# A change to a kernel

A Trainium2 kernel in Tile. Each change is traced through the code before it is run; then its result is given, and at the end why.

## The inputs

From the reference program:

~~~python
D_MODEL = 1024
BATCH = 1
SEQ = 512
DEPTH = 1
GRID_W = 64
CTX_LEN = 256
EPS = 1e-6
NA_HEADS = 8
HEAD_DIM = 64
NA_WIDTH = NA_HEADS * HEAD_DIM
NA_ROWS = 8
NA_COLS = 16
ROPE_THETA = 10000.0
SSD_HEADS = 8
SSD_HEAD_DIM = 64
SSD_WIDTH = SSD_HEADS * SSD_HEAD_DIM
SSD_GROUPS = 2
SSD_STATE = 128
SSD_CONV = 3
SSD_CHUNK = 128
GN = SSD_GROUPS * SSD_STATE
XBC_WIDTH = SSD_WIDTH + 2 * GN
MIX_WIDTH = NA_WIDTH + SSD_WIDTH
IN_WIDTH = 3 * NA_WIDTH + SSD_WIDTH + XBC_WIDTH + 2 * SSD_HEADS
D_FF = 2816
FFN_CONV = 3
N_MIXERS = 2
ATT_Q_HEADS = 16
ATT_KV_HEADS = 4
ATT_GROUP = ATT_Q_HEADS // ATT_KV_HEADS
ATT_HEAD_DIM = 64
WINDOW = 128
ATT_BLOCK = 128
REL_BUCKETS = 32
REL_MAX_DIST = 128
RET_HEADS = 4
RET_QK_DIM = D_MODEL // RET_HEADS
RET_V_DIM = 2 * RET_QK_DIM
RET_CHUNK = 128
ROPE_BASE = 10000.0
FFN_HIDDEN = -(-8 * D_MODEL // (3 * 256)) * 256
_drawn_inputs = setup_inputs
def setup_inputs(seed=0):
    out = dict(first_inputs(seed))
    for name, value in second_inputs(seed + 1).items():
        if name != "x":
            out[name + "_2"] = value
    return out
def setup_inputs(seed=0):
    import zlib
    import numpy as np
    out = dict(_drawn_inputs(seed))
    spreads = {}
    factors = {'ctx': 17.372,
     'rpb': 7.085,
     'ssd_conv_b': 8.0,
     'ssd_d': 8.0,
     'ffn_conv_b': 8.0,
     'att_sink_2': 8.0,
     'mix_norm_pre_2': 4.493,
     'mix_norm_post_2': 3.291,
     'ffn_norm_pre_2': 3.019,
     'ffn_norm_post_2': 4.415,
     'c_ctx': 5.075}
    for name, (base, spread) in spreads.items():
        noise = np.random.default_rng([zlib.crc32(name.encode()), seed]).standard_normal(out[name].shape)
        drawn = base * np.exp(spread * noise) if base else spread * noise
        out[name] = __import__('jax').numpy.asarray(drawn.astype(out[name].dtype))
    for name, factor in factors.items():
        out[name] = (out[name] * factor).astype(out[name].dtype)
    return out
~~~

## The kernel

This version passes the check below. Parts that the changes do not touch are left out, as marked.

~~~python
import os
from contextlib import ExitStack
import itertools
import numpy as np
import concourse.bass as bass
from concourse import mybir
from concourse._compat import with_exitstack
from concourse.masks import make_identity
F32 = mybir.dt.float32
F32R = mybir.dt.float32r
AF = mybir.ActivationFunctionType
ALU = mybir.AluOpType
PSUM = bass.MemoryType.PSUM
D = 1024
S = 512
LC = 256
NF = 22
NEG = -1e30
HEAD_SCALE = 0.125
COL_C, COL_CC, COL_C2 = 0, 8, 16
COL_N1, COL_N2, COL_MP, COL_FP = 24, 32, 40, 48
COL_B = 56
COL_B2 = 88
COL_CW, COL_CB = 120, 144
COL_FW, COL_FB = 152, 218
N_COLS = 256
ROW_G1, ROW_G2, ROW_G1_2, ROW_G2_2, ROW_MPOST, ROW_FPOST, ROW_FINAL, ROW_MISC = range(8)
BK0 = (0, 8, 24, 32)
BTYPE = (0, 1, 1, 2)
@with_exitstack
def tile_hybrid_then_windowed_gqa(ctx, tc, A, out, dbg=None):
    nc = tc.nc
    cp = ctx.enter_context(tc.tile_pool(name="cp", bufs=1))
    wp = ctx.enter_context(tc.tile_pool(name="wp", bufs=2))
    hp_ = ctx.enter_context(tc.tile_pool(name="hp", bufs=1))
    ctr = [0]
    def nm(base):
        ctr[0] += 1
        return f"{base}{ctr[0]}"
    def slots(pool, tag, bufs):
        def f(dt=F32, n=512):
            return pool.tile([128, n], dt, tag=tag, name=nm(tag), bufs=bufs)
        return f
    def H():
        return [hp_.tile([128, 8, S], F32R, tag=t, name=nm(t)) for t in ("hh", "hl")]
    SM, SS = slots(cp, "sm", 24), slots(cp, "ss", 3)
    ADA = slots(wp, "ada", 2)
    WH, WL = slots(wp, "wh", 4), slots(wp, "wl", 4)
    pp_ = ctx.enter_context(tc.tile_pool(name="ps", bufs=1, space=PSUM, reuse_waits="tile"))
    banks = [slots(pp_, f"bank{i}", 1) for i in range(8)]
    pst = {}
    def psum(**roles):
        for r, ids in roles.items():
            ring = itertools.cycle(ids)
            pst[r] = lambda ring=ring: banks[next(ring)]()
    PA = lambda: pst["pa"]()
    PT = lambda: pst["pt"]()
    PS = lambda: pst["s"]()
    PO = lambda: pst["po"]()
    psum(pa=(0, 1, 2, 3), pt=(4, 5), po=(6, 7))
    def CT(n, dt=F32, base="c"):
        k = nm(base)
        return cp.tile([128, n], dt, tag=k, name=k)
    mm = nc.tensor.matmul
    tr = nc.tensor.transpose
    act = nc.scalar.activation
    V = nc.vector
    GP = nc.gpsimd
    def mm3(o, lh, ll, rh, rl, start, stop):
        mm(o, lh, rh, start=start, stop=False)
        mm(o, lh, rl, start=False, stop=False)
        mm(o, ll, rh, start=False, stop=stop)
    jobs = []
    XB = [(2048, 256), (2560, 128), (2816, 128)]
# ... lines 75 to 85 left out
        for hp in range(4):
# ... lines 87 to 97 left out
    def fetch(i):
        src, k0, nk, pieces = plan[i]
        raw = wp.tile([128, 1024], F32, tag="wr", name=nm("wr"), bufs=3)
        c0, n = pieces[0]
        if n == D:
            home = A[src][128 * k0:128 * k0 + 128, :]
        elif n == 128:
            home = A[src + "_tiles"][c0 // 128]
        else:
            home = A[f"{src}_{c0}"][k0 // nk]
        nc.sync.dma_start(out=raw, in_=home)
        raws.append(raw)
    def load_w(src, k0, nk, pieces, room=None):
        i = taken[0]
        assert plan[i] == (src, k0, nk, pieces), (plan[i], src, k0, nk, pieces)
# ... lines 113 to 123 left out
        hi, lo = WH(F32R, 1024), WL(F32R, 1024)
# ... lines 125 to 130 left out
    a1 = mix.enter_context(tc.tile_pool(name="a1", bufs=1))
    first = ExitStack()
    p1 = first.enter_context(tc.tile_pool(name="p1", bufs=1, side="right"))
    SA, HC, SB, SN, ST = slots(a1, "a", 8), slots(a1, "hc", 8), slots(p1, "b", 13), slots(p1, "n", 9), slots(p1, "t", 3)
    SR, KL = slots(p1, "r", 3), slots(p1, "kl", 2)
    SC, SP, SEL = slots(p1, "sc", 2), slots(p1, "sp", 2), slots(p1, "sel", 2)
# ... lines 137 to 146 left out
    def ada1(j):
        def load(t, a):
            nc.sync.dma_start(out=t, in_=A["ada1"][j, :, a:a + t.shape[1]])
            return t
        a, b, c = load(ADA(n=1024), 0), load(SN(), 1024), load(SN(), 1536)
        return [a[:, 256 * k:256 * k + 256] for k in range(4)] + [t[:, 256 * k:256 * k + 256] for t in (b, c) for k in range(2)]
# ... lines 153 to 161 left out
    V.tensor_scalar(onesr, ident, 0.0, 1.0, op0=ALU.mult, op1=ALU.add)
# ... lines 163 to 169 left out
    def rstd_of(ss, n):
        ms = SM(n=2)
        V.tensor_scalar(ms[:, 0:1], ss, 1.0 / n, 1e-6, op0=ALU.mult, op1=ALU.add)
        GP.tensor_tensor(ms[:, 1:2], ms[:, 0:1], mhalf, op=ALU.pow)
        return ms[:, 1:2]
    def stats(halves, junk):
        ss = SM(n=4)
        for a in range(2):
            act(junk(), halves[a], AF.Square, accum_out=ss[:, a:a + 1])
        V.tensor_add(ss[:, 2:3], ss[:, 0:1], ss[:, 1:2])
        return rstd_of(ss[:, 2:3], D)
    def gemv(src, c0, ci):
        acc = wp.tile([128, 1024], F32, tag="acc", name=nm("acc"), bufs=1)
        for k in range(8):
            raw = ADA(n=1024)
            nc.sync.dma_start(out=raw, in_=src[128 * k:128 * k + 128, c0:c0 + D])
            if k == 0:
                V.tensor_scalar(acc, raw, csil[:, ci + k:ci + k + 1], None, op0=ALU.mult)
            else:
                V.scalar_tensor_tensor(acc, raw, csil[:, ci + k:ci + k + 1], acc, op0=ALU.mult, op1=ALU.add)
            yield
        return acc
    def halved(acc):
        hi, lo = WH(F32R, 1024), WL(F32R, 1024)
        act(hi, acc, AF.Copy)
        V.tensor_sub(lo, acc, hi)
        return hi, lo
    def sum_rows(p, parts, a):
        for t in parts:
            mm(p, onesr, t[:, a:a + 512], start=t is parts[0], stop=t is parts[1])
    def gemv_cols(acc, bank):
        parts, cols, junk = halved(acc), SS(n=20), ADA(n=1024)
        for a in range(0, D, 512):
            p = bank()
            sum_rows(p, parts, a)
            for f in range(4):
                o = 128 * f
                V.tensor_tensor_reduce(junk[:, a + o:a + o + 128], p[:, o:o + 128], ident, 1.0, 0.0, ALU.mult, ALU.add,
                                       cols[:, a // 128 + f:a // 128 + f + 1])
        return cols[:, 0:8]
    def brow(r, c0=0, n=D):
        return A["rows"][r:r + 1, c0:c0 + n].broadcast_to([128, n])
    def mod_job(o, src, c_sh, c_sc, ci, b_sh, b_sc, w, bank):
        acc = yield from gemv(src, c_sh, ci)
        V.tensor_add(o[:, 0:8], gemv_cols(acc, bank), col[:, b_sh:b_sh + 8])
        acc = yield from gemv(src, c_sc, ci)
        V.scalar_tensor_tensor(o[:, 8:16], gemv_cols(acc, bank), 1.0, col[:, b_sc:b_sc + 8], op0=ALU.add, op1=ALU.add)
        V.tensor_mul(o[:, 8:16], o[:, 8:16], col[:, w:w + 8])
    def gate_job(g, src, c0, ci, rb, rw, bank):
        acc = yield from gemv(src, c0, ci)
        b = ADA(n=1024)
        nc.sync.dma_start(out=b, in_=brow(rb))
        parts = halved(acc)
# ... lines 223 to 230 left out
    def step_jobs():
        while jobs:
            try:
                next(jobs[0])
                return
            except StopIteration:
                jobs.pop(0)
    def finish_jobs():
        while jobs:
            step_jobs()
# ... lines 241 to 243 left out
    def normed(rows):
        n, ss = len(rows), SS(n=20)
        for i, t in enumerate(rows):
            act(SR(), t[0], AF.Square, accum_out=ss[:, i:i + 1])
            V.tensor_tensor_reduce(SR(), t[1], t[1], 1.0, 0.0, ALU.mult, ALU.add, ss[:, n + i:n + i + 1])
        r = ss[:, 2 * n:3 * n]
        V.tensor_add(r, ss[:, 0:n], ss[:, n:2 * n])
        V.tensor_scalar(r, r, 1.0 / D, 1e-6, op0=ALU.mult, op1=ALU.add)
        GP.tensor_tensor(ss[:, 3 * n:4 * n], r, mhalf.to_broadcast([128, n]), op=ALU.pow)
        for a in range(2):
            for i, t in enumerate(rows):
                V.tensor_scalar(t[a], t[a], ss[:, 3 * n + i:3 * n + i + 1], None, op0=ALU.mult)
# ... lines 256 to 259 left out
    def gemv2(j):
        pm = PO()
        for k in range(8):
            g = slice(32 * (k % 4), 32 * (k % 4) + 32)
            mm(pm[g, 0:256], cs32[:, k, :], adas[j][k], start=k < 4, stop=k >= 4)
        return pm
    def columns(j, pm):
        row, sums = ST(), SM(n=4)
        V.tensor_copy(row[:, 0:256], pm[:, 0:256])
        for q in range(2):
            tr(pm[:, 256 + 128 * q:384 + 128 * q], row[:, 128 * q:128 * q + 128], ident)
        V.tensor_reduce(sums.rearrange("p (q v) -> p q v", q=2),
                        pm[:, 256:512].rearrange("p (q g v) -> p q v g", q=2, g=4)[:, :, 0:2, :],
                        axis=mybir.AxisListType.X, op=ALU.add)
        V.tensor_scalar(m1[:, 0, j, :], sums[:, 0:2], cb1[:, j:j + 1], col[:, COL_N1 + j:COL_N1 + j + 1],
                        op0=ALU.add, op1=ALU.mult)
        V.tensor_scalar(m1[:, 1, j, :], sums[:, 2:4], col[:, COL_B + j:COL_B + j + 1], None, op0=ALU.add)
    def features(rows, j, v, hi, lo, n):
        px, full = PT(), ST()
        for tb, r in enumerate(rows):
            tr(px[:, 128 * tb:128 * tb + 128], r[j // 4][:, 128 * (j % 4):128 * (j % 4) + 128], ident)
        sb = dict(scale=m1[:, 0, j, v:v + 1], bias=m1[:, 1, j, v:v + 1])
        act(full[:, :n], px[:, :n], AF.Identity, **sb)
        V.tensor_copy(hi, full[:, :n])
        V.tensor_sub(lo, full[:, :n], hi)
    def ctx_features(j):
        t = HC(F32R)
        features(cx, j, 1, t[:, 0:256], t[:, 256:512], LC)
        hch.append(t[:, 0:256])
        hcl.append(t[:, 256:512])
    normed(xh[0:2]); normed(xh[2:4])
    columns(0, gemv2(0))
    ps = [PA() for _ in range(4)]
    w2 = None
    for j in range(8):
        hi, lo = hTh[j], hTl[j]
# ... lines 296 to 304 left out
        for i in range(4):
            cs = slice(128 * i, 128 * i + 128)
            mm3(ps[i], w2[0][:, j % 2, cs], w2[1][:, j % 2, cs], hi, lo, j == 0, j == 7)
        if j == 4:
            cx = [[SN(), SN()] for _ in range(2)]
            for tb in range(2):
                for a in range(2):
                    nc.sync.dma_start(out=cx[tb][a], in_=A["ctx"][128 * tb:128 * tb + 128, 512 * a:512 * a + 512])
            normed(cx)
        if j > 4:
# ... lines 315 to 317 left out
    def conv_silu(p, n, ft, dst):
        w = [col[:, COL_CW + 8 * t + ft:COL_CW + 8 * t + ft + 1] for t in range(3)]
        act(dst, p[:, :n], AF.Identity, scale=w[1], bias=col[:, COL_CB + ft:COL_CB + ft + 1])
        V.scalar_tensor_tensor(dst[:, 1:n], p[:, 0:n - 1], w[0], dst[:, 1:n], op0=ALU.mult, op1=ALU.add)
        V.scalar_tensor_tensor(dst[:, 0:n - 1], p[:, 1:n], w[2], dst[:, 0:n - 1], op0=ALU.mult, op1=ALU.add)
        act(dst, dst, AF.Silu)
    def wide_tile(W, c0, hh, hl, n=S, w=None):
        wh, wl = w or load_w(W, 0, 8, [(c0, 128)])
        p = PA()
        for k in range(8):
            mm3(p[:, :n], wh[:, k, :], wl[:, k, :], hh[k][:, :n], hl[k][:, :n], k == 0, k == 7)
        return p, (wh, wl)
# ... lines 330 to 333 left out
    if dbg:
        dbg("hT0", hTh[0].bitcast(F32))
        dbg("xbc0", xbc[0])
    psum(pa=(6, 7, 0), s=(1, 2), pt=(4, 5), po=(3,))
    tri, cosT, sinT = (a1.tile([128, 512], F32, tag=t, name=t) for t in ("tri", "cosT", "sinT"))
    for t, c0 in ((tri, 0), (cosT, 512), (sinT, 1024)):
        nc.sync.dma_start(out=t, in_=A["consts"][:, c0:c0 + 512])
    Tf, Tb, Uf, Ub = (tri[:, 128 * i:128 * i + 128] for i in range(4))
    grp = CT(12, base="grp")
    nc.sync.dma_start(out=grp, in_=A["consts"][:, 1536:1548])
    misc = CT(64, base="misc")
    nc.sync.dma_start(out=misc, in_=brow(ROW_MISC, 512, 64))
    g1, mod2 = a1.tile([128, D], F32, tag="g1", name="g1"), CT(16, base="mod")
    jobs.append(gate_job(g1, A["ada_w"], 2048, COL_C, ROW_G1, None, PS))
    jobs.append(mod_job(mod2, A["ada_w"], 3072, 4096, COL_C, COL_B + 16, COL_B + 24, COL_N2, PS))
    dtw, dtwr = SC()[:, 0:128], SC(F32R)[:, 0:256]
    nc.sync.dma_start(out=dtw, in_=A["w_dt"])
    dk, dw = dtwr.rearrange("p (k s n) -> p k s n", k=8, s=2), dtw.rearrange("p (k n) -> p k n", k=8)
    V.tensor_copy(dk[:, :, 0, :], dw)
    V.tensor_sub(dk[:, :, 1, :], dw, dk[:, :, 0, :])
    p, p2 = PA(), PA()
    for q, hh, hl, n in ((p, hTh, hTl, S), (p2, hch, hcl, LC)):
        for k in range(8):
            mm(q[0:32, :n], dtwr[:, 32 * k:32 * k + 32], hh[k], start=k == 0, stop=False)
            mm(q[0:16, :n], dtwr[:, 32 * k:32 * k + 16], hl[k], start=False, stop=k == 7)
    dta, dtb, pick16 = ST(), ST(), SS(n=20)[:, 0:16]
    V.tensor_add(pick16[0:32, :], ident[0:32, 0:16], ident[0:32, 16:32])
    V.tensor_copy(dta[0:32, :], p[0:32, :])
    V.tensor_copy(dtb[0:32, :256], p2[0:32, :256])
    p = PT()
    for c in range(6):
        src = dta[0:32, 128 * c:128 * c + 128] if c < 4 else dtb[0:32, 128 * (c - 4):128 * (c - 4) + 128]
        mm(p[:, 16 * c:16 * c + 16], src, pick16[0:32, :], start=True, stop=True)
    dts = SP()
    raw, s_, q, u = (dts[:, 96 * i:96 * i + 96] for i in range(4))
    ea = dts[:, 384:400]
    V.tensor_tensor(raw.rearrange("p (c d) -> p c d", c=6), p[:, :96].rearrange("p (c d) -> p c d", c=6),
                    misc[:, None, 0:16].to_broadcast([128, 6, 16]), op=ALU.add)
    act(u, raw, AF.Abs)
    V.tensor_scalar(ea, misc[:, 16:32], -1.0, None, op0=ALU.mult)
    act(dts[:, 288:400], dts[:, 288:400], AF.Exp, scale=-1.0)
    V.tensor_scalar(s_, u, 2.0, None, op0=ALU.add)
    V.reciprocal(s_, s_)
    V.tensor_mul(s_, s_, u)
    V.tensor_mul(u, s_, s_)
    V.tensor_scalar(q, u, 1.0 / 19, None, op0=ALU.mult)
    for d in (17, 15, 13, 11, 9, 7, 5, 3):
        V.scalar_tensor_tensor(q, q, 1.0 / d, u, op0=ALU.add, op1=ALU.mult)
    V.scalar_tensor_tensor(q, q, 1.0, s_, op0=ALU.add, op1=ALU.mult)
    V.tensor_scalar(raw, raw, 0.0, None, op0=ALU.max)
    dt = CT(96, base="dtv")
    V.scalar_tensor_tensor(dt, q, 2.0, raw, op0=ALU.mult, op1=ALU.add)
    dA = CT(96, base="dA")
    V.scalar_tensor_tensor(dA.rearrange("p (c d) -> p c d", c=6), dt.rearrange("p (c d) -> p c d", c=6), -1.0,
                           ea[:, None, :].to_broadcast([128, 6, 16]), op0=ALU.mult, op1=ALU.mult)
    dA4 = dA.rearrange("p (c d h) -> p c d h", c=6, d=2)
    dt4 = dt.rearrange("p (c d h) -> p c d h", c=6, d=2)
# ... lines 391 to 394 left out
    for ft in xbc_order:
# ... lines 396 to 400 left out
        if ft < 6:
            p, _ = wide_tile(None, 0, hch, hcl, LC, w=w)
            if len(xbcc) % 2 == 0:
                tcx = SN()
            dst = tcx[:, 256 * (len(xbcc) % 2):256 * (len(xbcc) % 2) + 256]
            conv_silu(p, LC, ft, dst)
# ... lines 407 to 409 left out
    pe = PT()
    mm(pe[:, 0:32].rearrange("p (c h) -> p c h", c=4), Tf, dA4[:, 0:4, 0, :], start=True, stop=True)
    mm(pe[:, 32:64].rearrange("p (c h) -> p c h", c=4), Tb, dA4[:, 0:4, 1, :], start=True, stop=True)
    for a, U, d, c_far, c_near in ((64, Uf, 0, 5, 4), (112, Ub, 1, 4, 5)):
        mm(pe[:, a:a + 32].rearrange("p (c h) -> p c h", c=4), U, dA4[:, 0:4, d, :], start=True, stop=True)
        mm(pe[:, a + 8 * c_far:a + 8 * c_far + 8], U, dA4[:, c_far, d, :], start=True, stop=True)
        mm(pe[:, a + 8 * c_near:a + 8 * c_near + 8], U, dA4[:, c_near, d, :], start=True, stop=False)
        mm(pe[:, a + 8 * c_near:a + 8 * c_near + 8], ones, dA4[:, c_far, d, :], start=False, stop=True)
    mm(pe[:, 160:224], ones, dA[:, 0:64], start=True, stop=True)
    ex = CT(224, base="ex")
    act(ex, pe[:, :224], AF.Exp)
# ... lines 421 to 424 left out
    for d in range(2):
        V.tensor_mul(wv[:, d], ex[:, 64 + 48 * d:112 + 48 * d].rearrange("p (c h) -> p c h", c=6), dt4[:, :, d, :])
    both = ST()
    for g in range(2):
        src = pe[:, 0:64].rearrange("p (a h) -> p a h", h=8)[:, :, 4 * g:4 * g + 4]
        for i in range(4):
            V.tensor_scalar(both[:, 128 * g + 32 * i:128 * g + 32 * i + 32].rearrange("p (a e) -> p a e", e=4), src,
                            1.0 if i < 2 else -1.0, None, op0=ALU.mult)
    p = PT()
    for g in range(2):
        tr(p[:, 128 * g:128 * g + 128], both[:, 128 * g:128 * g + 128], ident)
    left, right, t = CT(256, F32R, base="lf"), [SA(F32R), SA(F32R)], ST()
    four = lambda t, r: t[r, :].rearrange("p (e i) -> p e i", e=4)
    top, second, low, last = slice(0, 64), slice(32, 64), slice(64, 128), slice(96, 128)
    mask = lambda r: grp[r, 0:4, None].to_broadcast([r.stop - r.start, 4, 128])
    for g in range(2):
        gs = slice(128 * g, 128 * g + 128)
        wide_cum = lambda r: p[r, None, gs].to_broadcast([r.stop - r.start, 4, 128])
        act(left[top, gs], ones[top, :], AF.Copy)
        V.tensor_copy(left[low, gs], p[low, gs])
        V.tensor_sub(left[last, gs], p[last, gs], left[last, gs])
        V.tensor_tensor(four(right[g], top), wide_cum(top), mask(top), op=ALU.mult)
        V.tensor_tensor(four(t, second), wide_cum(second), four(right[g], second), op=ALU.subtract)
        V.tensor_tensor(four(right[g], second), four(t, second), mask(second), op=ALU.mult)
        act(four(right[g], low), mask(low), AF.Copy)
    hd = lambda t, h: t.rearrange("p (h d) -> p h d", h=h)
    xc, bc = [], SN()
    for c in range(2):
        cs = slice(128 * c, 128 * c + 128)
        p = PT()
        for f in range(4):
            tr(p[:, 128 * f:128 * f + 128], xbcc[f][:, cs], ident)
        t = SN()
        act(t, p, AF.Copy)
        xc.append(t)
# ... lines 460 to 466 left out
    for d in range(2):
        ws = []
        for c in range(2):
            t = ST()
            V.tensor_tensor(hd(t, 8), hd(xc[c], 8), wv[:, d, 4 + c, :, None].to_broadcast([128, 8, 64]), op=ALU.mult)
            ws.append(t)
        p = PT()
        for g in range(2):
            for c in range(2):
                mm(p[:, 256 * g:256 * g + 256], bc[:, 256 * c + 128 * g:256 * c + 128 * g + 128],
                   ws[c][:, 256 * g:256 * g + 256], start=c == 0, stop=c == 1)
        h = SN()
        act(h, p, AF.Copy)
        h0.append(h)
# ... lines 481 to 484 left out
    def ssd(g):
        gh = slice(4 * g, 4 * g + 4)
        xn = []
        for c2 in range(2):
            p = PT()
            for i in range(2):
                for f in range(2):
                    c = 2 * c2 + i
                    tr(p[:, 256 * i + 128 * f:256 * i + 128 * f + 128],
                       xbc[2 * g + f][:, 128 * c:128 * c + 128], ident)
            t = SN()
            act(t, p, AF.Copy)
            xn += [t[:, 0:256], t[:, 256:512]]
        p = PT()
        for c in range(4):
            tr(p[:, 128 * c:128 * c + 128], xbc[4 + g][:, 128 * c:128 * c + 128], ident)
        bn = SN()
        V.tensor_copy(bn, p)
        hin = [[None] * 4 for _ in range(2)]
        for d in range(2):
            hin[d][3 * d] = h0[d][:, 256 * g:256 * g + 256]
        for i in range(3):
            w, p, h2 = ST(), PT(), SN()
            for d in range(2):
                c = (i, 3 - i)[d]
                cs = slice(256 * d, 256 * d + 256)
                V.tensor_tensor(hd(w[:, cs], 4), hd(xn[c], 4), wv[:, d, c, gh, None].to_broadcast([128, 4, 64]),
                                 op=ALU.mult)
                mm(p[:, cs], bn[:, 128 * c:128 * c + 128], w[:, cs], start=True, stop=True)
                V.tensor_tensor(hd(h2[:, cs], 4), hd(hin[d][c], 4), tot[:, c, d, gh, None].to_broadcast([128, 4, 64]),
                                op=ALU.mult)
                hin[d][(i + 1, 2 - i)[d]] = h2[:, cs]
            V.tensor_add(h2, p, h2)
        for c in range(4):
            tk = slice(128 * c, 128 * c + 128)
            seg = []
            for d in range(2):
                sel, p = SEL(F32R, 128), PS()
                act(sel, left[:, 128 * g:128 * g + 128], AF.Copy, scale=grp[:, 4 + 4 * d + c:5 + 4 * d + c])
                mm(p, sel, right[g], start=True, stop=True)
                seg.append(p)
            E = SC()
            act(E, seg[0], AF.Relu, scale=-1.0)
            V.scalar_tensor_tensor(E, seg[1], 0.0, E, op0=ALU.min, op1=ALU.subtract)
            act(E, E, AF.Exp)
            w1, w2_ = SP(), SP()
            for t, T, d in ((w1, Tf, 0), (w2_, Tb, 1)):
                GP.tensor_tensor(hd(t, 4), T[:, None, :].to_broadcast([128, 4, 128]),
                                 dt4[:, c, d, gh, None].to_broadcast([128, 4, 128]), op=ALU.mult)
            GP.tensor_tensor(w1, w1, w2_, op=ALU.add)
            p = PT()
            mm(p[:, :128], xbc[4 + g][:, tk], xbc[6 + g][:, tk], start=True, stop=True)
            V.tensor_tensor(hd(E, 4), hd(E, 4), p[:, None, :128].to_broadcast([128, 4, 128]), op=ALU.mult)
            V.tensor_mul(E, E, w1)
            if g == 0:
                ys.append(SA())
            y = ys[c][:, 256 * g:256 * g + 256]
            GP.tensor_tensor(hd(y, 4), hd(xn[c], 4),
                             misc[:, 32 + 4 * g:36 + 4 * g, None].to_broadcast([128, 4, 64]), op=ALU.mult)
            if c % 2 == 0:
                ydd = PO()
            yd = ydd[:, 256 * (c % 2):256 * (c % 2) + 256]
            for h in range(4):
                mm(yd[:, 64 * h:64 * h + 64], E[:, 128 * h:128 * h + 128], xn[c][:, 64 * h:64 * h + 64],
                   start=True, stop=True)
            V.tensor_add(y, yd, y)
            p = PS()
            for d in range(2):
                mm(p[:, 256 * d:256 * d + 256], xbc[6 + g][:, tk], hin[d][c], start=True, stop=True)
            t = ST()
            V.tensor_tensor(t.rearrange("p (d h e) -> p d h e", d=2, h=4), p.rearrange("p (d h e) -> p d h e", d=2, h=4),
                            cum[:, :, c, gh, None].to_broadcast([128, 2, 4, 64]), op=ALU.mult)
            V.tensor_add(y, y, t[:, 0:256])
            V.tensor_add(y, y, t[:, 256:512])
    yTh, yTl = [], []
    def ssd_out():
        nwrow = SR()
        nc.sync.dma_start(out=nwrow, in_=brow(ROW_MISC, 0, 512))
        ws = [load_w("w_in", 2 * kc, 2, [(1536, 512)]) for kc in range(4)]
        ps = []
        for tb in range(4):
            t = slice(128 * tb, 128 * tb + 128)
            ps.append(PA())
            for k in range(8):
                wh, wl = ws[k // 2]
                mm3(ps[tb], hTh[k][:, t], hTl[k][:, t], wh[:, k % 2, :], wl[:, k % 2, :], k == 0, k == 7)
        for c in range(4):
            y, z = ys[c], SN()
            act(z, ps[c], AF.Silu)
            V.tensor_mul(y, y, z)
            ss = SM(n=2)
            act(z, y, AF.Square, accum_out=ss[:, 0:1])
            r = rstd_of(ss[:, 0:1], 512)
            V.scalar_tensor_tensor(y, y, r, nwrow, op0=ALU.mult, op1=ALU.mult)
            if dbg:
                dbg(f"y{c}", y)
            p = PT()
            for f in range(4):
                tr(p[:, 128 * f:128 * f + 128], y[:, 128 * f:128 * f + 128], ident)
            hi, lo = [(HC, SA)[c // 2](F32R) for _ in range(2)]
            act(hi, p, AF.Copy)
            V.tensor_sub(lo, p, hi)
            yTh.append(hi)
            yTl.append(lo)
    cr = lambda t: t.rearrange("p (r c) -> p c r", r=8)
    rc = lambda t: t.rearrange("p (c r) -> p c r", r=8)
    def rope(p):
        sw, t = SR(), SR()
        for b in range(4):
            o = 32 * (b ^ 1)
            act(rc(sw[32 * b:32 * b + 32, :]), cr(p[o:o + 32, :]), AF.Copy)
        V.tensor_tensor(rc(t), cr(p), rc(cosT), op=ALU.mult)
        V.tensor_mul(sw, sw, sinT)
        GP.tensor_tensor(t, t, sw, op=ALU.add)
        return t
    def project(hp):
        kp, w = wide_tile("w_in", 512 + 128 * hp, hTh, hTl)
        kcp, _ = wide_tile(None, 0, hch, hcl, LC, w=w)
        k = rope(kp)
        kk, kl = [SB(F32R), SB(F32R)], [SB(F32R), SB(F32R)]
        kc, kcl = SB(F32R), KL(F32R)
        for i in range(2):
            own, other = slice(64 * i, 64 * i + 64), slice(64 - 64 * i, 128 - 64 * i)
            ci = slice(256 * i, 256 * i + 256)
            for o in (own, other):
                act(kk[i][o, :], k[own, :], AF.Copy)
                act(kc[o, ci], kcp[own, :LC], AF.Copy)
            V.tensor_sub(kl[i][own, :], k[own, :], kk[i][own, :])
            V.tensor_sub(kcl[own, ci], kcp[own, :LC], kc[own, ci])
            act(kl[i][other, :], kl[i][own, :], AF.Copy)
            act(kcl[other, ci], kcl[own, ci], AF.Copy)
        qp, _ = wide_tile("w_in", 128 * hp, hTh, hTl)
        q = rope(qp)
        q2 = [SB(F32R), SB(F32R)]
        for i in range(2):
            own, other = slice(64 * i, 64 * i + 64), slice(64 - 64 * i, 128 - 64 * i)
            act(q2[i][own, :], q[own, :], AF.Copy, scale=HEAD_SCALE)
            V.scalar_tensor_tensor(q2[i][other, :], q[own, :], HEAD_SCALE, q2[i][own, :].bitcast(F32),
                                   op0=ALU.mult, op1=ALU.subtract)
        vp, w = wide_tile("w_in", 1024 + 128 * hp, hTh, hTl)
        vcp, _ = wide_tile(None, 0, hch, hcl, LC, w=w)
        vT, vcT = SR(), SR()
        act(rc(vT), cr(vp), AF.Copy)
        V.tensor_copy(vcT[:, :LC], vcp[:, :LC])
        vw = []
        for b2 in range(2):
            p = PA()
            for i in range(4):
                a = 8 * BK0[2 * b2 + i // 2] + 128 * (i % 2)
                tr(p[:, 128 * i:128 * i + 128], vT[:, a:a + 128], ident)
            t = SN()
            if b2:
                V.tensor_copy(t, p)
            else:
                act(t, p, AF.Copy)
            vw += [[t[:, 0:128], t[:, 128:256]], [t[:, 256:384], t[:, 384:512]]]
        p = PA()
        for i in range(2):
            tr(p[:, 128 * i:128 * i + 128], vcT[:, 128 * i:128 * i + 128], ident)
        vcr = SN()
        V.tensor_copy(vcr[:, :256], p[:, :256])
        vc = [vcr[:, 0:128], vcr[:, 128:256]]
        return q2, kk, kl, kc, kcl, vw, vc
    atT = []
    def attend(hp, ops):
        q2, kk, kl, kc, kcl, vw, vc = ops
        an, po2 = ST(), PO()
        for i in range(2):
            h = 2 * hp + i
            b1, b2 = SN(), SN()
            nc.sync.dma_start(out=b1.rearrange("p (t k) -> p t k", t=2),
                              in_=A["bias1"][h, 0:2].rearrange("t p k -> p t k"))
            nc.sync.dma_start(out=b2[:, 0:256], in_=A["bias1"][h, 2])
            bias = (b1[:, 0:256], b1[:, 256:512], b2[:, 0:256])
            po, st = po2[:, 256 * i:256 * i + 256], SS(n=20)
            for b in range(4):
                s = PS()
                qa = q2[i][:, 128 * b:128 * b + 128]
                w, ci = slice(8 * BK0[b], 8 * BK0[b] + 256), slice(256 * i, 256 * i + 256)
                for o, hi, lo in ((slice(0, 256), kk[i][:, w], kl[i][:, w]), (slice(256, 512), kc[:, ci], kcl[:, ci])):
                    mm(s[:, o], qa, hi, start=True, stop=False)
                    mm(s[:, o], qa, lo, start=False, stop=True)
                sc = SC()
                V.tensor_tensor_reduce(sc[:, 0:256], s[:, 0:256], bias[BTYPE[b]], -1.0, 3e38, ALU.add, ALU.min,
                                       st[:, b:b + 1])
                V.tensor_tensor_reduce(sc[:, 256:512], s[:, 256:512], zeros.to_broadcast([128, 256]), -1.0,
                                       st[:, b:b + 1], ALU.add, ALU.min, st[:, 4 + b:5 + b])
                act(sc, sc, AF.Exp, scale=-1.0, bias=st[:, 4 + b:5 + b], accum_out=st[:, 8 + b:9 + b])
                pt = PT()
                for j in range(4):
                    tr(pt[:, 128 * j:128 * j + 128], sc[:, 128 * j:128 * j + 128], ident)
                P = SP()
                act(P, pt, AF.Copy)
                o = po[:, 64 * b:64 * b + 64]
                for j in range(4):
                    vsrc = vw[b][j] if j < 2 else vc[j - 2]
                    mm(o, P[:, 128 * j:128 * j + 128], vsrc[:, 64 * i:64 * i + 64], start=j == 0, stop=j == 3)
            V.reciprocal(st[:, 12:16], st[:, 8:12])
            V.tensor_tensor(an.rearrange("p (b e d) -> p b e d", b=4, e=2)[:, :, i, :], hd(po, 4),
                            st[:, 12:16, None].to_broadcast([128, 4, 64]), op=ALU.mult)
        if dbg:
            dbg(f"an{hp}", an)
        p = PT()
        for b in range(4):
            tr(p[:, 128 * b:128 * b + 128], an[:, 128 * b:128 * b + 128], ident)
        hi, lo = [(SA, HC)[hp // 2](F32R) for _ in range(2)]
        act(cr(hi), rc(p), AF.Copy)
        V.tensor_tensor(cr(lo), rc(p), cr(hi), op=ALU.subtract)
        atT.append((hi, lo))
    ssd(0)
    ops = project(0)
    ssd(1)
    for hp in range(4):
        attend(hp, ops)
        if hp < 3:
            ops = project(hp + 1)
    ssd_out()
    finish_jobs()
    first.close()
    xp = ctx.enter_context(tc.tile_pool(name="xp", bufs=1, side="right", reuse_waits="tile"))
    x = []
    for tb in range(4):
        t = xp.tile([128, D], F32, tag=f"x{tb}", name=f"x{tb}")
        nc.sync.dma_start(out=t, in_=A["x"][128 * tb:128 * tb + 128, :])
        x.append(t)
    two, third = ADA, slots(xp, "ada3", 1)
    ada_ring = itertools.cycle((two, two, third))
    ADA = lambda dt=F32, n=512: next(ada_ring)(dt, n)
    XT, GATE, XN, TM = slots(xp, "xt", 3), slots(xp, "gate", 2), slots(xp, "xn", 6), slots(xp, "tm", 2)
    junk_ = xp.tile([128, 512], F32, tag="jk", name="jk")
    JK = lambda: junk_
    psum(pa=(0, 6, 4, 5), pt=(1, 2, 3, 7))
    late = []
    def tick(n):
        for item in late:
            item[0] -= n
        while late and late[0][0] <= 0:
            late.pop(0)[1]()
    def nat_out(src, lhs, evac, ks, after=None, room=None, roomy=2):
        early = len(ks) - max(4, roomy)
        ps = [[PT(), PT()], [PT(), PT()], [PA(), PA()], [PA(), PA()]]
        def step(tb, k, w, start, stop, cols=(0, 1)):
            lh, ll = lhs(tb, k)
            for l, r in ((lh, w[0]), (lh, w[1]), (ll, w[0])):
                for a in cols:
                    mm(ps[tb][a], l, r[a], start=start and l is lh and r is w[0],
                       stop=stop and l is ll)
        def row_w(k, room=None):
            w = load_w(src, k, 1, [(0, D)], room)
            return w if room else [halves(t[:, 0, :]) for t in w]
        lead = []
        if early <= 4:
            for i, k in enumerate(ks[:early]):
                lead.append(row_w(k))
                step(0, k, lead[i], i == 0, False)
        for i, k in enumerate(ks[:early]):
            w = lead[i] if lead else row_w(k)
            for tb in range(1 if lead else 0, 4):
                step(tb, k, w, i == 0, False)
        for k in ks[early:]:
            lhs(0, k)
        last = [(k, row_w(k, room if k in ks[len(ks) - roomy:] else None)) for k in ks[early:]]
        for tb in range(4):
            for a in range(2):
                for k, w in last:
                    step(tb, k, w, False, k == ks[-1], (a,))
                    tick(0.5)
                evac(tb, a, ps[tb][a])
            if after:
                after(tb)
    def lhs_mix(tb, k):
        t = slice(128 * tb, 128 * tb + 128)
        if k < 4:
            return atT[k][0][:, t], atT[k][1][:, t]
        f = slice(128 * (k - 4), 128 * (k - 3))
        return yTh[tb][:, f], yTl[tb][:, f]
    def residual(g):
        def f(tb, a, p):
            cs = slice(512 * a, 512 * a + 512)
            t = XT()
            V.tensor_mul(t, p, g[:, cs])
            V.tensor_add(x[tb][:, cs], x[tb][:, cs], t)
        return f
    def halves(t):
        return [t[:, 0:512], t[:, 512:1024]]
    def to_hT(mod, row=None):
        h, wts = [], []
        def fill(tb):
            if tb == 0:
                h.extend(H())
                if row is not None:
                    wts.append(ADA(n=1024))
                    nc.sync.dma_start(out=wts[0], in_=brow(row))
            t = slice(128 * tb, 128 * tb + 128)
            n = [XN(), XN()]
            xs = halves(x[tb])
# ... lines 781 to 787 left out
            for a in range(2):
                GP.tensor_tensor(xw[a], xs[a], wts[0][:, 512 * a:512 * a + 512], op=ALU.mult)
            for i, src in enumerate((xs, xw)):
                for a in range(2):
                    act(JK(), src[a], AF.Square, accum_out=ss[:, 2 * i + a:2 * i + a + 1])
            V.tensor_add(ss[:, 4:6], ss[:, 0:4:2], ss[:, 1:4:2])
            V.tensor_scalar(ss[:, 4:6], ss[:, 4:6], 1.0 / D, None, op0=ALU.mult)
            V.tensor_scalar(ss[:, 6:7], ss[:, 4:5], 1e-6, None, op0=ALU.add)
            V.scalar_tensor_tensor(ss[:, 7:8], ss[:, 6:7], 1e-6, ss[:, 5:6], op0=ALU.mult, op1=ALU.add)
            r = SM(n=2)
            GP.tensor_tensor(r, ss[:, 6:8], mhalf.to_broadcast([128, 2]), op=ALU.pow)
            act(n[1], xw[1], AF.Copy, scale=r[:, 1:2])
            V.tensor_scalar(n[0], xw[0], r[:, 1:2], None, op0=ALU.mult)
            late.append([7 if tb == 0 else 5, lambda: turn(n, t)])
            for a in range(2):
                act(xs[a], xw[a], AF.Copy, scale=r[:, 0:1])
        def turn(n, t):
            for a in range(2):
# ... lines 806 to 808 left out
                for i in range(4):
                    k = 4 * a + i
                    act(full[:, 128 * i:128 * i + 128], p[:, 128 * i:128 * i + 128], AF.Identity,
                        scale=mod[:, 8 + k:9 + k], bias=mod[:, k:k + 1])
                hh, hl = (u[:, 4 * a:4 * a + 4, t] for u in h)
                f = full.rearrange("p (k n) -> p k n", k=4)
# ... lines 815 to 818 left out
    wo = mix.enter_context(tc.tile_pool(name="wo", bufs=1))
# ... lines 820 to 823 left out
    def wide(W, hh, hl, cols, use):
        ps, ws = [], []
        for half in range(2):
            t = slice(256 * half, 256 * half + 256)
            for i in range(4):
                if half == 0:
# ... lines 830 to 834 left out
                if half:
                    use(i, ps[i])
                else:
                    tick(2 if i < 3 else 99)
        for i in range(4, len(cols)):
            p, _ = wide_tile(W, cols[i], [hh[:, k, :] for k in range(8)], [hl[:, k, :] for k in range(8)])
            use(i, p)
    def ffn(Wu, Wd, hT, conv, evac, after=None):
        es = ExitStack()
        fp = es.enter_context(tc.tile_pool(name=nm("ffn"), bufs=1, reuse_waits="tile"))
        ACT_ = slots(fp, "act", 30)
        actT = {}
        def use(i, p):
            ft = 2 * (i // 4) + i % 2
            if i % 4 < 2:
                g = ACT_()
                if conv:
                    w = [col[:, COL_FW + NF * t + ft:COL_FW + NF * t + ft + 1] for t in range(3)]
                    act(g, p, AF.Identity, scale=w[1], bias=col[:, COL_FB + ft:COL_FB + ft + 1])
                    V.scalar_tensor_tensor(g[:, 1:S], p[:, 0:S - 1], w[0], g[:, 1:S], op0=ALU.mult, op1=ALU.add)
                    V.scalar_tensor_tensor(g[:, 0:S - 1], p[:, 1:S], w[2], g[:, 0:S - 1], op0=ALU.mult, op1=ALU.add)
                    act(g, g, AF.Silu)
                else:
                    act(g, p, AF.Silu)
                actT[ft] = g
            else:
                V.tensor_mul(actT[ft], p, actT[ft])
        wide(Wu, *hT, up_cols, use)
        finish_jobs()
        split = {}
        def lhs(tb, k):
            if k not in split:
                hi, lo = ACT_(F32R), ACT_(F32R)
                act(hi, actT[k], AF.Copy)
                V.tensor_sub(lo, actT[k], hi)
                split[k] = (hi, lo)
            hi, lo = split[k]
            return hi[:, 128 * tb:128 * tb + 128], lo[:, 128 * tb:128 * tb + 128]
# ... lines 873 to 880 left out
    hT, fill = to_hT(mod3, ROW_FINAL)
    ffn("ffn_w_up", "ffn_w_down", h1, True, residual(g2), fill)
    es = ExitStack()
    ap_ = es.enter_context(tc.tile_pool(name="att2", bufs=1, reuse_waits="tile"))
    Q, VV, BI = slots(ap_, "q", 16), slots(ap_, "v", 2), slots(ap_, "bi", 2)
    hh, hl = hT
    kk, kl = [None] * 4, [None] * 4
    Wq = "att_w_qkv"
    nsink = CT(16, base="nsink")
# ... lines 890 to 893 left out
    def use_qkv(i, p):
        for s in range(2):
            own, other = slice(64 * s, 64 * s + 64), slice(64 - 64 * s, 128 - 64 * s)
            t = Q(F32R)
            if i < 2:
# ... lines 899 to 902 left out
                V.tensor_sub(lo[other, :], p[own, :], t[own, :])
                kk[2 * i + s], kl[2 * i + s] = t, lo
            else:
                act(t[own, :], p[own, :], AF.Copy, scale=HEAD_SCALE)
                V.scalar_tensor_tensor(t[other, :], p[own, :], HEAD_SCALE, t[own, :].bitcast(F32),
# ... lines 908 to 910 left out
    def head(h):
        kvh, s2 = h // 4, h % 2
        bt = BI(n=384)
        nc.sync.dma_start(out=bt, in_=A["bias2"][h])
        st, scs = SS(n=20), []
        if s2 == 0:
            sums.append(RS(n=8))
        rs = sums[-1]
        spans = [(max(0, n - 1), min(4, n + 2)) for n in range(4)]
        for n, (j0, j1) in enumerate(spans):
            w = 128 * (j1 - j0)
            b0 = 128 * (j0 - n + 1)
            qa = slice(128 * n, 128 * n + 128)
            ka = slice(128 * j0, 128 * j1)
            s = PS()
            mm(s[:, :w], qs[h][:, qa], kk[kvh][:, ka], start=True, stop=False)
            mm(s[:, :w], qs[h][:, qa], kl[kvh][:, ka], start=False, stop=True)
            sc = XN(n=384)
            V.tensor_tensor_reduce(sc[:, :w], s[:, :w], bt[:, b0:b0 + w], -1.0, nsink[:, h:h + 1],
                                   ALU.add, ALU.min, st[:, n:n + 1])
            act(sc[:, :w], sc[:, :w], AF.Exp, scale=-1.0, bias=st[:, n:n + 1], accum_out=st[:, 4 + n:5 + n])
            scs.append(sc)
        act(st[:, 8:12], st[:, 0:4], AF.Exp, bias=sk[:, h:h + 1])
        V.tensor_add(rs[:, 4 * s2:4 * s2 + 4], st[:, 4:8], st[:, 8:12])
        ph, pl = (ap_.tile([128, 4, 512], F32R, tag=f"on{a}", name=nm("p")).rearrange("p a b -> p (a b)")
                  for a in range(2))
        for n, (j0, j1) in enumerate(spans):
            nk, sc = j1 - j0, scs[n]
            pt = PT()
            for i in range(nk):
                tr(pt[:, 128 * i:128 * i + 128], sc[:, 128 * i:128 * i + 128], ident)
            at = 256 * j0 + 128 * n + 128
            hi, lo = (t[:, at:at + 256 * nk].rearrange("p (k n) -> p k n", k=nk)[:, :, 0:128] for t in (ph, pl))
            src = pt[:, :128 * nk].rearrange("p (k n) -> p k n", k=nk)
            act(hi, src, AF.Copy)
            V.tensor_sub(lo, src, hi)
        po = PO()
        for j in range(4):
            n0, n1 = max(0, j - 1), min(4, j + 2)
            a = 384 * j + 128 * (n0 - j + 1)
            for part in (ph, pl):
                mm(po[:, 128 * n0:128 * n1], vv[j][:, 128 * kvh:128 * kvh + 128], part[:, a:a + 128 * (n1 - n0)],
                   start=j == 0 and part is ph, stop=j == 3 and part is pl, skip_group_check=True)
        own, other = slice(64 * s2, 64 * s2 + 64), slice(64 - 64 * s2, 128 - 64 * s2)
        if s2 == 0:
            op.append(TM())
        o = op[-1]
        act(o[own, :], po[other, :], AF.Copy)
        V.tensor_add(o[own, :], po[own, :], o[own, :])
        if s2:
            V.reciprocal(rs, rs)
            pr = PT()
            rx = XT()
            for s in range(2):
                V.tensor_copy(rx.rearrange("p (n s d) -> p n s d", n=4, s=2)[:, :, s, :],
                              rs[:, 4 * s:4 * s + 4, None].to_broadcast([128, 4, 64]))
            for n in range(4):
                tr(pr[:, 128 * n:128 * n + 128], rx[:, 128 * n:128 * n + 128], ident)
# ... lines 969 to 974 left out
    def use_and_attend(i, p):
        use_qkv(i, p)
        if i == 3:
            ws = [load_w(Wq, 4 * a, 4, [(1280, 256)]) for a in range(2)]
            for t2 in range(2):
                pv = PA()
                for b in range(2):
                    t = slice(256 * t2 + 128 * b, 256 * t2 + 128 * b + 128)
                    for k in range(8):
                        mm3(pv[:, 256 * b:256 * b + 256], hh[:, k, t], hl[:, k, t], ws[k // 4][0][:, k % 4, :],
                            ws[k // 4][1][:, k % 4, :], k == 0, k == 7)
                t = VV(F32R, 1024)
                tv = t.rearrange("p (g s d) -> p g s d", g=8, s=2)
                act(tv[:, :, 0, :], hd(pv, 8), AF.Copy)
                V.tensor_sub(tv[:, :, 1, :], hd(pv, 8), tv[:, :, 0, :])
                vv.extend([t[:, 0:512], t[:, 512:1024]])
            psum(pa=(6, 4), s=(1, 2, 3), pt=(7, 0), po=(5,))
        if i >= 3:
            for h in (2 * (i - 3), 2 * (i - 3) + 1):
# ... lines 994 to 997 left out
    def lhs_o(tb, k):
        hi, lo = oT[k]
        c = slice(128 * tb, 128 * tb + 128)
        return hi[:, c], lo[:, c]
    def post(gw):
        half = []
        def f(tb, a, p):
            if a == 0:
                half.append(SM(n=4))
            ss, cs, t = half[0], slice(512 * a, 512 * a + 512), XT()
            V.tensor_mul(t, p, gw[:, cs])
            act(JK(), p, AF.Square, accum_out=ss[:, a:a + 1])
            half.append(t)
            if a:
                V.tensor_add(ss[:, 2:3], ss[:, 0:1], ss[:, 1:2])
                r = rstd_of(ss[:, 2:3], D)
                for b, t in enumerate(half[1:]):
                    cs = slice(512 * b, 512 * b + 512)
                    V.scalar_tensor_tensor(x[tb][:, cs], t, r, x[tb][:, cs], op0=ALU.mult, op1=ALU.add)
                half.clear()
        return f
    psum(pa=(1, 2, 3, 7), pt=(6, 4, 5, 0))
    hT, fill = to_hT(mod4)
    spare = [t[:, i, :] for t in (ap_.tile([128, 4, 512], F32R, tag=f"on{a}", name=f"wo{a}") for a in range(2))
# ... lines 1022 to 1026 left out
    def store(tb):
        for a in range(2):
            cs = slice(512 * a, 512 * a + 512)
            nc.sync.dma_start(out=out[128 * tb:128 * tb + 128, cs], in_=x[tb][:, cs])
    gw2 = GATE(n=1024)
    jobs.append(gate_job(gw2, A["ada_w_2"], 5120, COL_C2, ROW_G2_2, ROW_FPOST, PT))
    ffn("ffn_w_in", "ffn_w_out", hT, False, post(gw2), store)
def _bucket(rel):
    n = abs(rel)
    b = n if n < 8 else 8 + sum(n >= e for e in (12, 16, 23, 32, 46, 64, 91))
    return b + (16 if rel > 0 else 0)
def _layout(inp):
    g = {k: np.asarray(v) for k, v in inp.items()}
    cols = np.zeros((N_COLS, 128), np.float32)
    def put(at, v):
        v = np.reshape(v, (-1, 128))
        cols[at:at + len(v)] = v
# ... lines 1044 to 1076 left out
        kc, kr = np.divmod(np.arange(256), 8)
# ... lines 1078 to 1081 left out
        st = np.clip(qc - 8, 0, 48)
        ok = (kcol >= st) & (kcol < st + 16)
        idx[ty] = np.where(ok, dr * 31 + np.clip(dc, 0, 30), 465)
    bias1 = pad[:, idx]
# ... lines 1086 to 1102 left out
    by_col = lambda m: np.tile(m.reshape(8, 64, 64).transpose(2, 1, 0).reshape(64, 512), (2, 1)).astype(np.float32)
# ... lines 1104 to 1108 left out
    def tiles(w, k):
        n = 1024 // k
        t = w.reshape(8 // k, k, 128, w.shape[1] // n, n).transpose(0, 3, 2, 1, 4)
        return t.reshape(-1, 128, 1024)
# ... lines 1113 to 1126 left out
def kernel(**inputs):
# ... lines 1128 to 1132 left out
    for name, a in _layout(inputs).items():
        a = np.ascontiguousarray(a)
        arrays[f"in_{name}"] = a
        aps[name] = nc.dram_tensor(f"in_{name}", a.shape, mybir.dt.from_np(a.dtype), kind="ExternalInput").ap()
    out = nc.dram_tensor("out_0", (S, D), F32, kind="ExternalOutput").ap()
# ... lines 1138 to 1142 left out
~~~

## The check

Each version is built for the chip and then run in the instruction-level simulator with its race detector on. The run must end, and the outputs must be finite and agree with the reference within bounds. A version can fail by a data race, a semaphore race, a deadlock, NaN or inf, wrong values, a read of memory that it has not written, or a refusal by the build. The simulator fills memory that was never written with NaN and refuses most reads of bytes that still belong to an earlier tile. Tile gives a tile its slot at its first write; tiles of one tag take their slots in the order in which the code first writes them, while other ready work may be reordered; a deadlock over slots is found when the kernel is built.

## Change 1, to the kernel above

~~~diff
--- before.py
+++ after.py
@@ -597,6 +597,12 @@
         V.tensor_mul(sw, sw, sinT)
         GP.tensor_tensor(t, t, sw, op=ALU.add)
         return t
+    def values(p):
+        t = SN(F32R)
+        v, src = t.rearrange("p (j s d) -> p j s d", j=4, s=2), p.rearrange("p (j d) -> p j d", j=4)
+        act(v[:, :, 0, :], src, AF.Copy)
+        V.tensor_sub(v[:, :, 1, :], src, v[:, :, 0, :])
+        return [t[:, 0:256], t[:, 256:512]]
     def project(hp):
         kp, w = wide_tile("w_in", 512 + 128 * hp, hTh, hTl)
         kcp, _ = wide_tile(None, 0, hch, hcl, LC, w=w)
@@ -632,31 +638,26 @@
             for i in range(4):
                 a = 8 * BK0[2 * b2 + i // 2] + 128 * (i % 2)
                 tr(p[:, 128 * i:128 * i + 128], vT[:, a:a + 128], ident)
-            t = SN()
-            if b2:
-                V.tensor_copy(t, p)
-            else:
-                act(t, p, AF.Copy)
-            vw += [[t[:, 0:128], t[:, 128:256]], [t[:, 256:384], t[:, 384:512]]]
+            for c in range(2):
+                vw.append(values(p[:, 256 * c:256 * c + 256]))
         p = PA()
         for i in range(2):
             tr(p[:, 128 * i:128 * i + 128], vcT[:, 128 * i:128 * i + 128], ident)
-        vcr = SN()
-        V.tensor_copy(vcr[:, :256], p[:, :256])
-        vc = [vcr[:, 0:128], vcr[:, 128:256]]
+        vc = values(p[:, :256])
         return q2, kk, kl, kc, kcl, vw, vc
     atT = []
     def attend(hp, ops):
         q2, kk, kl, kc, kcl, vw, vc = ops
-        an, po2 = ST(), PO()
+        an, b2 = a1.tile([128, 512], F32, tag="tri", name=nm("an")), SN()
+        nc.sync.dma_start(out=b2.rearrange("p (h k) -> p h k", h=2),
+                          in_=A["bias1"][2 * hp:2 * hp + 2, 2].rearrange("h p k -> p h k"))
         for i in range(2):
             h = 2 * hp + i
-            b1, b2 = SN(), SN()
+            b1 = SN()
             nc.sync.dma_start(out=b1.rearrange("p (t k) -> p t k", t=2),
                               in_=A["bias1"][h, 0:2].rearrange("t p k -> p t k"))
-            nc.sync.dma_start(out=b2[:, 0:256], in_=A["bias1"][h, 2])
-            bias = (b1[:, 0:256], b1[:, 256:512], b2[:, 0:256])
-            po, st = po2[:, 256 * i:256 * i + 256], SS(n=20)
+            bias = (b1[:, 0:256], b1[:, 256:512], b2[:, 256 * i:256 * i + 256])
+            po, st = PO(), SS(n=20)
             for b in range(4):
                 s = PS()
                 qa = q2[i][:, 128 * b:128 * b + 128]
@@ -673,15 +674,20 @@
                 pt = PT()
                 for j in range(4):
                     tr(pt[:, 128 * j:128 * j + 128], sc[:, 128 * j:128 * j + 128], ident)
-                P = SP()
-                act(P, pt, AF.Copy)
-                o = po[:, 64 * b:64 * b + 64]
+                hi, lo = SP(F32R), ST(F32R)
+                act(hi, pt, AF.Copy)
+                V.tensor_sub(lo, pt, hi)
+                o = po[:, 128 * b:128 * b + 128]
                 for j in range(4):
-                    vsrc = vw[b][j] if j < 2 else vc[j - 2]
-                    mm(o, P[:, 128 * j:128 * j + 128], vsrc[:, 64 * i:64 * i + 64], start=j == 0, stop=j == 3)
+                    v = (vw[b][j] if j < 2 else vc[j - 2])[:, 128 * i:128 * i + 128]
+                    c = slice(128 * j, 128 * j + 128)
+                    mm(o, hi[:, c], v, start=j == 0, stop=False, skip_group_check=True)
+                    mm(o[:, 0:64], lo[:, c], v[:, 0:64], start=False, stop=j == 3, skip_group_check=True)
+            parts, a = po.rearrange("p (b s d) -> p b s d", b=4, s=2), an.rearrange("p (b e d) -> p b e d", b=4, e=2)[:, :, i, :]
+            act(a, parts[:, :, 1, :], AF.Copy)
+            V.tensor_tensor(a, parts[:, :, 0, :], a, op=ALU.add)
             V.reciprocal(st[:, 12:16], st[:, 8:12])
-            V.tensor_tensor(an.rearrange("p (b e d) -> p b e d", b=4, e=2)[:, :, i, :], hd(po, 4),
-                            st[:, 12:16, None].to_broadcast([128, 4, 64]), op=ALU.mult)
+            V.tensor_tensor(a, a, st[:, 12:16, None].to_broadcast([128, 4, 64]), op=ALU.mult)
         if dbg:
             dbg(f"an{hp}", an)
         p = PT()
~~~

### Trace

1. Hunks in order.
 - `values(p)` is new: one `SN(F32R)` tile (tag `n`, 9 slots, [128, 512]), with ACT writing the hi parts and VectorE the lo parts.
 - `project`: each `b2` trip now calls `values` twice instead of writing one `SN()`. `vc` also comes from `values`.
 - `attend` head: `an` moves from `ST()` to `a1` tag `tri`. `b2` becomes one SN tile per call, loaded by one DMA, and `b1` stays one per head. `po` becomes one `PO()` per head (bank 3).
 - `attend` inner loop: the probabilities are split into `SP(F32R)` and `ST(F32R)`. `o` widens from 64 to 128 columns, with two matmuls per `j`.
 - `attend` tail: the two halves of `po` are added into `an`, then scaled in place.

2. Does `values` index correctly? The input is [128, 256], so j=4 gives d=64. The tile is 512 = 4·2·64. For `c=0`, j=0 and 1 are the two heads of key tile 0, and j=2 and 3 those of tile 1. `t[:, 0:256]` is therefore tile 0 with head 0 at 0:128 (hi 0:64, lo 64:128) and head 1 at 128:256. The reader takes `[:, 128 * i:128 * i + 128]`, which matches. `vw` gets four entries in the order b = 2·b2 + c, as `vw[b][j]` needs. For `vc`, `p[:, :256]` holds the two context tiles in the same form. Each SN tile is fully written before it is read.

3. Are the engine operands legal? `act` reads PSUM and writes SBUF. `V.tensor_sub(v lo, src, v hi)` has one PSUM input and one SBUF input. The Trainium skill's PSUM page allows VectorE at most one tensor input from PSUM, so this holds. The same holds for `V.tensor_sub(lo, pt, hi)` and `V.tensor_tensor(a, parts[:, :, 0, :], a)`. Both matmul operands are F32R.

4. Does the accumulation survive the whole-bank clear? For block b, `start` falls at j=0 on `po[:, 128b:128b+128]`. The Trainium skill's PSUM page says such a matmul clears the written bits of the whole 2 KiB bank, but not the data. Blocks run one after another on TensorE, so when block 1 starts, block 0 has had its last add. Within a block, the j=0 hi matmul sets bits on all 128 columns. The lo matmul then adds into columns 0:64, and later j's add too. The sum of the halves is hi·vhi + lo·vhi + hi·vlo, which is the intended product. Four blocks of 128 columns fill exactly 512 fp32, one bank. This closes.

5. Does `an` on tag `tri` destroy the triangular masks? `tri` in `a1` has one slot. Its readers are `Tf`, `Tb`, `Uf` and `Ub`, the last being `Tf`/`Tb` in `ssd(1)`, c=3. `attend(0)` comes later, so the first write of `an` waits for those reads. The four `an` tiles then follow each other, each released after its transposes (a `dbg` read is optional). The shape is the same, [128, 512] F32, and a `tri` read after `ssd(1)` is not seen in the printed lines.

6. `PO` rotates over bank 3 alone. Head 0's `po` is read by `act` and the add before head 1's first matmul into it, and neither read needs head 1. `st[:, 8:12]` is read afterwards as before. `b2` takes [2, 128, 256] as p h k, and 256·i picks the head. These close.

7. Slot count of tag `n` (`SN`, 9 slots), in code order. Before `ssd(0)`, `h0` holds two tiles. `ssd(0)` adds 2 (`xn`) + 1 (`bn`) + 3 (`h2`), giving 8 live. These six finish without help from later code. The two `h0` tiles remain, because `ssd(1)` reads `h0[d][:, 256:512]`.

8. `project(0)` runs before `ssd(1)`. It formerly wrote 3 SN tiles and now writes 4 (`vw`) + 1 (`vc`) = 5. Their only matmul readers are in `attend(0)`, which comes after `ssd(1)`. Live: 2 + 5 = 7. `ssd(1)` writes two `xn` tiles: 9 of 9. `bn = SN()` is the tenth. Which of the nine can be released before `V.tensor_copy(bn, p)`?

9. The old count has to be explained first: 2 + 3 + 2 + `bn` + `h2` of i=0 = 9, so `h2` of i=1 was also a tenth there. It could get a slot. By then `h2` of i=0 has been written, so `h0[0]` has had its read in the i=0 `tot` multiply. Its last reader is then the c=0 matmul `mm(p[:, 256 * d:256 * d + 256], xbc[6 + g][:, tk], hin[d][c], ...)` with d=0, in a `PS` bank. That needs only the `sel`/`seg`/`E` work and not the missing `h2`, so other ready work can reach it. The eleventh can take `bn`'s slot after the i=2 matmul. The old version was two tiles over and still had exits.

10. The same search with the tenth tile being `bn`:
 - `h0[0]` and `h0[1]` are each read at i=0 by the `V.tensor_tensor(hd(h2[:, cs], 4), ...)` that first writes `h2`. That `h2` is the eleventh tile of the tag, and it cannot get a slot before `bn` has. So `h0` stays.
 - The `xn` tiles are read by `yd` matmuls after `V.tensor_tensor(hd(E, 4), hd(E, 4), p...)`, where `p = PT()` receives the C·B product. The `PT` ring is (4, 5). Bank X holds the transposes for `bn` until `bn` is written, and i=0, 1, 2 take Y, X, Y, each by a matmul that reads `bn`. The c=0 `PT` falls on X, after i=1's tile, so it cannot be written. `xn` stays.
 - The five `project(0)` tiles are read in `attend(0)` by the value matmuls. Those need `sc`, which needs `bias` from `b1` and `b2`, themselves SN tiles after `bn` in the tag's order. They stay.

11. So all nine holders wait on `bn` and `bn` waits on one of the nine. Since tiles of one tag are first written in code order, no reordering of other work opens it. Could left-out lines change this? `SN` with 9 slots, `h0`, `values`, `project` and `ssd` are all printed. The left-out lines between the `h0` loop and `ssd` cannot remove the printed reads of `h0` in `ssd(1)`.

12. Remaining places, briefly. In the `attend` steady state, SN holds 5 + 1 + 2 = 8 of 9, which fits. `ST` now supplies `lo` per block, released after the block's matmuls, and `an` no longer holds one of its three slots. `SP` with two slots alternates. None of these fails earlier.

13. Weighing: values, accumulation, masks and operand rules all close. The one fault is the cycle on tag `n` at `bn` of `ssd(1)`, certain on every schedule and found when slots are assigned at the build. The forecast is a deadlock.

Verdict before the run: it deadlocks (chance of passing: 4 in 100).

### Result

The version deadlocked.

~~~text
DeadlockException: Deadlock detected!
Tile sp371_1721 (needed by I-1723, InstTensorTensor from kernel.py::532) is waiting for a slot of tag 'sp' of pool 'p1' (bufs=2); all of that tag's slots are held by sp359_1685, sp370_1720.
Tile bank1368_1713 (needed by I-1715, InstMatmult from kernel.py::524) is waiting for a slot of tag 'bank1' of pool 'ps' (bufs=1); all of that tag's slots are held by bank1363_1701.
Tile sel377_1746 (needed by I-1748, InstActivation from kernel.py::523) is waiting for a slot of tag 'sel' of pool 'p1' (bufs=2); all of that tag's slots are held by sel367_1712, sel375_1742.
Tile n344_1641 (needed by I-1642, InstTensorCopy from kernel.py::502) is waiting for a slot of tag 'n' of pool 'p1' (bufs=9); all of that tag's slots are held by n228_1171, n232_1182, n332_1599, n333_1602, n335_1610, n336_1613, n338_1619, n340_1627, n342_1634.
Tile b458_2118 (needed by I-2133, InstTensorTensor from kernel.py::618) is waiting for a slot of tag 'b' of pool 'p1' (bufs=13); all of that tag's slots are held by b170_768, b191_944, b302_1445, b303_1446, b304_1447, b305_1448, b306_1449, b321_1525, b322_1526, b455_2115, b456_2116, b457_2117, b459_2119.
Tile wh630_2985 (needed by I-2987, InstActivation from kernel.py::194) is waiting for a slot of tag 'wh' of pool 'wp' (bufs=4); all of that tag's slots are held by wh538_2515, wh552_2605, wh561_2654, wh628_2981.
Tile bank7541_2522 (needed by I-2523, InstMatmult from kernel.py::70) is waiting for a slot of tag 'bank7' of pool 'ps' (bufs=1); all of that tag's slots are held by bank7478_2249.
Tile bank0542_2547 (needed by I-2548, InstMatmult from kernel.py::70) is waiting for a slot of tag 'bank0' of pool 'ps' (bufs=1); all of that tag's slots are held by bank0481_2260.
Tile bank6555_2612 (needed by I-2613, InstMatmult from kernel.py::70) is waiting for a slot of tag 'bank6' of pool 'ps' (bufs=1); all of that tag's slots are held by bank6484_2271.
[cut]
~~~

## Trying a fix

Steps 8 to 11 found this. `n344_1641` is `bn` of `ssd(1)`; the nine holders are the two `h0` tiles (`n228`, `n232`), the five of `project(0)` (`n332` to `n338`) and two `xn` tiles (`n340`, `n342`). A repair must keep those five out of `ssd(1)`; calling `ssd(1)` first does so without more SBUF.

~~~diff
--- before.py
+++ after.py
@@ -699,6 +699,6 @@
         atT.append((hi, lo))
     ssd(0)
+    ssd(1)
     ops = project(0)
-    ssd(1)
     for hp in range(4):
         attend(hp, ops)
~~~

`ssd(1)` now needs 2 + 2 + 1 + 3 = 8 tiles of tag `n`, and `ssd(0)`'s six retire without it. `project(0)` and `attend(0)` then need 5 + 1 + 2 = 8. `ssd` calls no `load_w`, so the plan order stands. The new risk is a changed order of the jobs' `PS` tiles, which `ssd(1)` does not wait for. A fault hidden in the widened attention remains possible, but the swap adds no data dependency and no memory. Chance of passing: 85 in 100.

The patched version passed the check.

The run confirms that with `ssd(1)` written before `project(0)`, every wait for a slot can be met and the outputs agree; the patched version was not run on a chip. The patch cures the fault for the check and keeps every hunk of the change. It gives up the place of `project(0)` between the two `ssd` calls. Keeping the five tiles out of `ssd(1)` is one repair and not a must: two more slots of tag `n`, where SBUF has the room, would again leave slots for `bn` and the first `h2`. Where the jobs are stepped during the projections is in left-out lines, so whether the swap changes the order of the jobs' `PS` tiles rests on those lines.

## Why change 1 failed

The deciding rule is stated with the check: tiles of one tag are first written in the order of the code. A slot therefore opens for a waiting tile only if all remaining uses of the tile that holds it can run without the waiting tile and without any later tile of that tag. Before the change `project(0)` kept three tiles of tag `n` across `ssd(1)` instead of five, so `bn` and the first `h2` still had slots. With that `h2` written, `h0[0]` had only its read at c=0 left, which waits for no later tile of the tag, and could then give up its slot.

On a chip. The build stops while the instructions are being ordered, so no program exists and nothing reaches a chip.

The trace in hindsight. Steps 7 to 11 decided it and hold: they counted the tiles, named `bn` as the tenth and followed each holder to a wait behind it. Step 9 explains why eleven tiles against nine slots still had exits before the change. The patched version keeps the wider `po` accumulation, `an` on tag `tri` and one `PO` per head, so its run bears out what steps 4, 5 and 6 concluded for the check. Step 11 weighed the left-out lines, and the trace named no second fault.

To carry over. When a change makes a producer function write more tiles of a shared tag, count the tiles live across whatever code runs between that producer and its consumer, and check that a slot for the next tile of the tag can be freed by work that does not itself wait for that next tile or for a later one of the tag.
